# A change to a kernel

A Trainium2 kernel in raw Bass. Each change is traced through the code before it is run; then its result is given, and at the end why.

## The inputs

From the reference program:

~~~python
D_MODEL = 1024
BATCH = 1
SEQ = 256
DEPTH = 2
GRID_W = 64
CTX_LEN = 256
N_MIXERS = 3
CHUNK = 64
EPS = 1e-6
ALPHA = (2 * DEPTH) ** 0.25
BETA = (8 * DEPTH) ** -0.25
M_INNER = 2 * D_MODEL
M_HEADS = 4
M_DV = M_INNER // M_HEADS
M_DQK = M_DV // 2
M_CONV = 3
A_HEADS = 8
A_QLORA = 384
A_KVLORA = 256
A_DNOPE = 128
A_DROPE = 64
A_DV = 128
ROPE_BASE = 10000.0
Q_BLOCK = 128
G_HEADS = 4
G_DK = D_MODEL // (2 * G_HEADS)
G_DV = D_MODEL // G_HEADS
G_RANK = 16
G_TAU = 16.0
FFN_DIM = 2816
FFN_CONV = 3
D_MIX = D_MODEL
N_MIXERS_2 = 4
GROUP_W = D_MIX // N_MIXERS_2
N_PARTS = 10
D_IN = N_PARTS * GROUP_W
CONV_A_K = 31
DIFF_HEADS = 4
DIFF_DQK = GROUP_W // (2 * DIFF_HEADS)
DIFF_DV = 2 * DIFF_DQK
ROPE_HALF = DIFF_DQK // 2
CHUNK_2 = 128
SG_GROUPS = 4
SG_DIM = GROUP_W // SG_GROUPS
CONV_D_K = 3
D_FF = 4 * D_MODEL
_drawn_inputs = setup_inputs
def setup_inputs(seed=0):
    out = dict(first_inputs(seed))
    for name, value in second_inputs(seed + 1).items():
        if name != "x":
            out[name + "_2"] = value
    return out
def setup_inputs(seed=0):
    import zlib
    import numpy as np
    out = dict(_drawn_inputs(seed))
    spreads = {}
    factors = {'ada_b': 3.916,
     'ffn_conv_b': 8.0,
     'm_conv_b': 6.625,
     'm_norm_g': 8.0,
     'a_w_dq': 8.0,
     'a_q_norm': 8.0,
     'a_w_uq': 8.0,
     'a_w_dkv': 4.399,
     'a_kv_norm': 8.0,
     'a_w_ukv': 3.143,
     'a_w_out': 4.073,
     'conv_a_b_2': 8.0,
     'ln_a_g_2': 7.239,
     'ln_a_b_2': 64.0,
     'lam_q1_2': 3.938,
     'lam_k1_2': 5.672,
     'lam_q2_2': 8.0,
     'lam_k2_2': 8.0,
     'subln_g_2': 7.194,
     'sg_ln_g_2': 7.737,
     'sg_ln_b_2': 64.0,
     'sg_b_2': 7.562,
     'norm2_g_2': 3.477}
    for name, (base, spread) in spreads.items():
        noise = np.random.default_rng([zlib.crc32(name.encode()), seed]).standard_normal(out[name].shape)
        drawn = base * np.exp(spread * noise) if base else spread * noise
        out[name] = jnp.asarray(drawn.astype(out[name].dtype))
    for name, factor in factors.items():
        out[name] = (out[name] * factor).astype(out[name].dtype)
    return out
~~~

## The kernel

This version passes the check below. Parts that the changes do not touch are left out, as marked.

~~~python
import math
from contextlib import ExitStack
import numpy as np
import concourse.bass as bass
from concourse import mybir
F32 = mybir.dt.float32
F32R = mybir.dt.float32r
ALU = mybir.AluOpType
ACT = mybir.ActivationFunctionType
AX_X = mybir.AxisListType.X
P = 128
D = 1024
DT = D // P
CTX = 256
T = 512
LAT = slice(CTX, T)
# ... lines 17 to 19 left out
FFN_T = 22
MLA_H = 8
RING = 4
BANKS = 4
UNIT = 1024
LEAD = 2
# ... lines 26 to 38 left out
def rng(full):
    return slice(0, T) if full else LAT
# ... lines 41 to 43 left out
    def __init__(self, name, source, k_tiles, groups, full=True, token_major=False, freed_by="act", row0=0,
                 kc=None, order=None):
        self.name, self.source, self.k_tiles, self.groups = name, source, k_tiles, groups
        self.full, self.token_major, self.freed_by, self.row0 = full, token_major, freed_by, row0
        self.width = len(groups[0])
# ... lines 49 to 51 left out
        self.nch = len(self.chunks)
# ... lines 53 to 63 left out
def conv_taps():
    first = [(k, 0) for k in range(12)]
    both = [(k, j) for i in range(19) for k, j in ((i, 1), (12 + i, 0))]
    return first + both + [(k, 1) for k in range(19, 31)]
def plan():
# ... lines 69 to 76 left out
        for half in range(2):
# ... lines 78 to 96 left out
        full = l == 0
# ... lines 98 to 101 left out
        for half in range(2):
# ... lines 103 to 105 left out
    units, tiles, used, done = [], [], 0, 0
    free = {"act": 0, "dve": 0}
    for ph in out:
        ph.u0, ph.t0 = len(units), len(tiles)
        ph.free0 = free[ph.freed_by]
# ... lines 111 to 121 left out
    macs, mout = [], out[4].u0
    todo = [f for f in range(4 * ADA_LAYER) if f >= ADA0]
    for u, (ph, g, c, _, _) in enumerate(units):
# ... lines 125 to 131 left out
LIN, PHASES, UNITS, TILES, ADA_MACS = plan()
# ... lines 133 to 138 left out
def dotted_before(name):
    return sum(u < LIN[name].u0 for u, _ in ADA_MACS)
BLOCK_MACS = sum(f < 2 * ADA_LAYER for _, f in ADA_MACS)
# ... lines 142 to 148 stand in the diff
    for name, n in spec:
        out[name] = at
# ... lines 151 to 157 left out
V1, NV1 = columns(VEC1_SPEC)
# ... lines 159 to 166 left out
def two_stacks(nc, A):
    with ExitStack() as ctx:
# ... lines 169 to 171 left out
        def sem(name):
            if name not in sems:
                sems[name] = ctx.enter_context(nc.semaphore(name))
            return sems[name]
# ... lines 176 to 182 left out
        ones = sb("ones", [P, P])
        ident = sb("ident", [P, P])
        vec1 = sb("vec1", [P, NV1])
# ... lines 186 to 188 left out
        eps = sb("eps", [P, 1])
# ... lines 190 to 193 left out
        X = xv[:, 0:8 * T].rearrange("p (t n) -> p t n", n=T)
        TMP = xv[:, 8 * T:16 * T].rearrange("p (t n) -> p t n", n=T)
        V = xv[:, :].rearrange("p (s e) -> p s e", e=4 * T)
        MEAN, RSTD = TMP[:, 6], TMP[:, 7]
# ... lines 198 to 268 left out
        PS = ctx.enter_context(nc.psum_tensor("PS", [P, 8, T], F32))
# ... lines 270 to 272 left out
        def SQ(n):
            return TMP[:, 4 + n % 2]
# ... lines 275 to 302 left out
        def _(pool):
# ... lines 304 to 314 left out
            for h in range(NH):
                for i in range(8):
                    d, b = divmod(i, 4)
                    pool.wait_ge(sem("expw"), 8 * h + i + 1)
                    lo, hi = w_span(b)
# ... lines 320 to 336 left out
            pool.dma_start(X[:, :, 0:CTX], A["ctx2"]).then_inc(sem("ctx2_in"), 16)
# ... lines 338 to 343 left out
                                   A["sgb"][l, g:g + 1, :].broadcast_to([64, P])).then_inc(sem("mix_in"), 16)
            pool.wait_ge(sem("final"), 8)
# ... lines 346 to 352 stand in the diff
                    mm = pe.matmul(PS[:, q, :], ones[0:1, :], cond_row[:, q * T:(q + 1) * T], start=True, stop=True)
                mm.then_inc(sem("crow_mm"), 1)
# ... lines 355 to 365 left out
            def linear(name, hi, lo, ready=(), each=None, behind=None, between=None):
                ph = LIN[name]
                for what, value in ready:
                    pe.wait_ge(sem(what), value)
                r = rng(ph.full)
                for g in range(FRONT.get(name, 0), len(ph.groups)):
                    for c, ks in enumerate(ph.chunks):
                        u = ph.u0 + g * ph.nch + c
                        s = w_slot(u)
                        pe.wait_ge(sem("w_split"), u + 1)
                        for m in range(ph.tpg):
                            t = ph.t0 + g * ph.tpg + m
                            if c == 0 and t >= BANKS:
                                freed, n = TILES[t - BANKS]
                                pe.wait_ge(sem(f"free_{freed}"), n)
                            for kk, k in enumerate(ks):
                                if each and g == 0 and m == 0:
                                    pe.wait_ge(sem(each[0]), each[1] + k + 1)
                                if ph.token_major:
                                    at = slice(kk * ph.width, (kk + 1) * ph.width)
                                    pairs = [(hi(k)[:, m * P:(m + 1) * P], w_hi[:, s, at]),
                                             (hi(k)[:, m * P:(m + 1) * P], w_lo[:, s, at]),
                                             (lo(k)[:, m * P:(m + 1) * P], w_hi[:, s, at])]
                                    out = PS[:, t % BANKS, 0:ph.width]
                                else:
                                    at = slice(kk * ph.width + m * P, kk * ph.width + (m + 1) * P)
                                    pairs = [(w_hi[:, s, at], hi(k)), (w_hi[:, s, at], lo(k)), (w_lo[:, s, at], hi(k))]
                                    out = PS[:, t % BANKS, r]
                                for i, (a, b) in enumerate(pairs):
                                    mm = pe.matmul(out, a, b, start=(k == 0 and i == 0),
                                                   stop=(k == ph.k_tiles - 1 and i == 2))
                            if c == ph.nch - 1:
                                mm.then_inc(sem("tile_done"), 1)
                            elif m == ph.tpg - 1:
                                mm.then_inc(sem("unit_used"), 1)
                        if between:
                            between(g, c)
                    if behind:
                        behind(g)
# ... lines 405 to 432 left out
            def sum_squares(n, bank, cols, lhs, width):
                for i in range(n):
                    if i == 0:
                        if ncall[0] > 0:
                            pe.wait_ge(sem("var"), ncall[0])
                        ncall[0] += 1
                    nsq[0] += 1
                    pe.wait_ge(sem("sq_made"), nsq[0])
                    pe.matmul(PS[:, bank, cols], lhs, SQ(nsq[0] - 1)[:, 0:width], start=(i == 0), stop=(i == n - 1))\
                        .then_inc(sem("sq_used"), 1)
            def keep_busy(n):
                for _ in range(n):
# ... lines 445 to 464 stand in the diff
            mx = (lambda k: m_hi[:, k, :], lambda k: m_lo[:, k, :])
            heads = (hs_hi, lambda k: m_lo[:, k, :])
            hx = lambda full: (lambda k: h_hi[:, k, rng(full)], lambda k: h_lo[:, k, rng(full)])
            hid = lambda full: (lambda k: hid_hi[:, k, rng(full)], lambda k: hid_lo[:, k, rng(full)])
# ... lines 469 to 531 left out
            def turn_weights(h):
                for b in range(4):
# ... lines 534 to 537 left out
                    lo, _ = w_span(b)
# ... lines 539 to 578 left out
            def feed_forward(tag, full, n_h):
                mean, n = tag[0] == "f", 11 if tag[0] == "f" else 16
# ... lines 581 to 623 left out
            for i in range(16):
# ... lines 625 to 629 left out
                for s in range(4):
                    mm = pe.transpose(PS[:, 4 + i % 2, s * P:(s + 1) * P], TMP[:, i % 2, s * P:(s + 1) * P], ident[:])
                mm.then_inc(sem("att_t"), 1)
# ... lines 633 to 646 stand in the diff
                toks = range(4) if full else range(2, 4)
                slots = att_slots(full)
# ... lines 649 to 651 left out
                def z_tile(i):
                    g, m = divmod(i, 2)
                    pe.wait_ge(sem("free_act"), zp.free0 + i - 1)
# ... lines 655 to 669 left out
                    mm.then_inc(sem("xsum"), 1)
# ... lines 671 to 688 left out
                    pe.wait_ge(sem("var"), ncall[0])
# ... lines 690 to 696 left out
                    pe.wait_ge(sem("var"), ncall[0])
# ... lines 698 to 741 left out
                    pe.wait_ge(sem("sq_made"), nsq[0])
                    pe.matmul(PS[:, bank, r], drot[:, 1, :], SQ(nsq[0] - 1)[:, 0:n], start=True, stop=True)\
                        .then_inc(sem("sq_used"), 1)
# ... lines 745 to 812 left out
        def _(act):
            nsplit, nsq, nsd, chain = [0], [0], [0], [0]
            def split_to(n):
                while nsplit[0] < min(n, len(UNITS)):
                    u = nsplit[0]
                    s, w = w_slot(u), A["units_width"][u]
                    act.wait_ge(sem(f"raw_in{s}"), 16 * (u // RING + 1))
                    if u >= RING:
                        act.wait_ge(sem(UNITS[u - RING][3]), UNITS[u - RING][4])
                    act.activation(w_hi[:, s, 0:w], raw[:, s, 0:w], ACT.Copy).then_inc(sem("w_hi"), 1)
                    nsplit[0] += 1
            def phase(name, evacuate):
                ph = LIN[name]
                for g in range(len(ph.groups)):
                    split_to(ph.u0 + (g + 1) * ph.nch + LEAD)
                    for m in range(ph.tpg):
# ... lines 829 to 838 stand in the diff
                    act.wait_ge(sem("xsum"), xsum)
                else:
                    act.wait_ge(sem("sq_used"), nsq_after[nsd[0]])
                nsd[0] += 1
                act.activation(ap, PS[:, bank, cols], ACT.Ln, scale=1.0 / count, bias=eps[:]).then_inc(sem("var"), 1)
                act.wait_ge(sem("var"), nsd[0])
                act.activation(ap, ap, ACT.Exp, scale=-0.5).then_inc(sem("rstd"), 1)
            act.wait_ge(sem("consts_in"), 96)
            act.wait_ge(sem("eps"), 1)
# ... lines 848 to 869 left out
                act.wait_ge(sem("free_dve"), LIN["up"].free0 + i + 1)
# ... lines 871 to 920 left out
            def decays(h):
                for i in range(8):
                    d, b = divmod(i, 4)
                    lo, hi = w_span(b)
                    first = P if (d, b) == (1, 1) else 0
# ... lines 926 to 951 left out
            for h in range(NH):
# ... lines 953 to 960 left out
                for b in range(4):
                    lo, hi = w_span(b)
                    act.activation(WD[:, 0, lo:hi], WD[:, 0, lo:hi], ACT.Identity, scale=inv[:, 0, b:b + 1]).then_inc(sem("wscale"), 1)
# ... lines 964 to 971 left out
            split_to(LIN["mout"].u0 + LEAD)
            head_squares(3)
            head_norm(3)
# ... lines 975 to 999 stand in the diff
                act.wait_ge(sem("xn"), 8 * n + t + 1)
                act.activation(X[:, t, cols], X[:, t, cols], ACT.Identity, bias=bias).then_inc(sem("xb"), 1)
            def conv_ffn(tag, full, n):
                r = rng(full)
                for half in range(2):
                    ph = LIN[f"{tag}in{half}"]
                    split_to(ph.u0 + ph.nch + LEAD)
                    for f in range(11):
                        act.wait_ge(sem("free_dve"), ph.free0 + 2 * f + 1)
                        act.activation(TMP[:, 2 + f % 2, r], TMP[:, f % 2, r], ACT.Silu).then_inc(sem("sg"), 1)
                        split_to(ph.u0 + (f + 2) * ph.nch + LEAD)
                        act.wait_ge(sem("free_dve"), ph.free0 + 2 * f + 2)
                        act.activation(hid_hi[:, f, r], TMP[:, 4 + f % 2, r], ACT.Copy).then_inc(sem("hid_hi"), 1)
                        if half == 0 and f < 8:
# ... lines 1014 to 1020 stand in the diff
                    ph = LIN[f"{tag}in{half}"]
                    base = hid0[tag] + 16 * half
                    def hi(i):
                        act.wait_ge(sem("prod"), base - 44 + i + 1)
                        act.activation(hid_hi[:, i, r], TMP[:, 4 + i % 2, r], ACT.Copy).then_inc(sem("hid_hi"), 1)
                    def relu(i, t):
# ... lines 1027 to 1029 left out
                        act.activation(TMP[:, i % 2, r], PS[:, t % BANKS, r], ACT.Relu).then_inc(sem("free_act"), 1)
# ... lines 1031 to 1033 left out
                    hi(15)
                    if half == 0:
# ... lines 1036 to 1044 stand in the diff
                def evacuate(i, t):
                    act.wait_ge(sem("tile_done"), t + 1)
                    act.activation(aps(i), PS[:, t % BANKS, rng(full)], ACT.Copy).then_inc(sem("free_act"), 1)
                return evacuate
            phase("dkv", copy_to(lambda i: ckv[:, i, :]))
            for t in range(2):
                act.wait_ge(sem("free_act"), LIN["dkv"].free0 + t + 1)
# ... lines 1052 to 1078 left out
            def o_hi(h):
                act.wait_ge(sem("att_o"), h + 1)
                act.activation(h_hi[:, h, LAT], PS[:, 2 + h % 2, 0:CTX], ACT.Copy).then_inc(sem("o_hi"), 1)
            only_split("uqr")
            for i in range(16):
                act.wait_ge(sem("att_nb"), i + 1)
                c = 8 * (i % 2)
                act.activation(TMP[:, i % 2, :], PS[:, i % 2, :], ACT.Exp, bias=small[:, 8 + c:9 + c], scale=MLA_SCALE,
                               accum_out=small[:, 9 + c:10 + c]).then_inc(sem("att_e"), 1)
                if i:
# ... lines 1089 to 1102 stand in the diff
                    split_to(ph.u0 + min(g + 1, 4) * ph.nch + LEAD)
                    for t in (2 * g - 2, 2 * g - 1) if g else ():
                        act.wait_ge(sem("free_dve"), ph.free0 + t + 1)
                        square(X[:, t, r], T if full else CTX)
            def rms(n_h, full, chunk, par):
                r = rng(full)
                root(RSTD[:, r], 5, r, D, RMS_SUMS.get(n_h))
                h_tiles(n_h, full, chunk, par)
            item = [16]
# ... lines 1112 to 1122 stand in the diff
                slots = att_slots(full)
                base, att0 = item[0], 8 + 4 * l
# ... lines 1125 to 1152 left out
                    act.wait_ge(sem("sq_used"), nsq_after[nsd[0]])
                    nsd[0] += 1
                    act.activation(ap, PS[:, bank, r], ACT.Ln, scale=1.0 / count, bias=eps[:]).then_inc(sem("var"), 1)
                def root_exp(ap, k):
                    act.wait_ge(sem("var"), k)
                    act.activation(ap, ap, ACT.Exp, scale=-0.5).then_inc(sem("rstd"), 1)
# ... lines 1159 to 1238 left out
                for j in range(2):
# ... lines 1240 to 1242 left out
                    act.activation(TMP[:, (5 + j) % 4, r], conv[:, j, r], ACT.Silu, bias=vec2[:, b:b + 1],
                                   scale=vec2[:, g:g + 1]).then_inc(sem("conv_y"), 1)
# ... lines 1245 to 1253 left out
        def _(dve):
            nstep = [0]
            nsplit, nvar, chain, nmean, ny, natt, nmod = [0], [0], [0], [0], [0], [0], [0]
            dve.memset(eps[:], EPS).then_inc(sem("eps"), 1)
            def split_to(n):
                while nsplit[0] < min(n, len(UNITS)):
                    u = nsplit[0]
                    s, w = w_slot(u), A["units_width"][u]
                    dve.wait_ge(sem("w_hi"), u + 1)
                    dve.tensor_tensor(w_lo[:, s, 0:w], raw[:, s, 0:w], w_hi[:, s, 0:w].bitcast(F32), ALU.subtract)\
                        .then_inc(sem("w_split"), 1)
                    nsplit[0] += 1
                    for i, (at, f) in enumerate(ADA_MACS):
                        if at == u:
                            modulation_unit(i, f)
# ... lines 1269 to 1280 left out
            def chained():
                chain[0] += 1
                return chain[0]
# ... lines 1284 to 1289 left out
            def only_split(name):
                split_to(LIN[name].u0 + len(LIN[name].groups) * LIN[name].nch + LEAD)
            def rstd(added=False):
                nvar[0] += 1
                nmean[0] += added
                dve.wait_ge(sem("rstd"), nvar[0])
            def mean(count, cols):
                nmean[0] += 1
                dve.wait_ge(sem("xsum"), nmean[0])
                dve.tensor_scalar(MEAN[:, cols], PS[:, 4, cols], 1.0 / count, None, ALU.mult).then_inc(sem("dve_chain"), 1)
                dve.wait_ge(sem("dve_chain"), chained())
            def modulation(layer, lo, hi, nv=2, gains=()):
                par = layer % 2
# ... lines 1303 to 1318 left out
                        dve.tensor_scalar(scale, scale, 1.0, None, ALU.add).then_inc(sem("dve_chain"), 1)
                        dve.wait_ge(sem("dve_chain"), chained())
# ... lines 1321 to 1323 left out
                            dve.tensor_tensor(scale, scale, gain, ALU.mult).then_inc(sem("dve_chain"), 1)
                            dve.wait_ge(sem("dve_chain"), chained())
# ... lines 1326 to 1332 left out
                    dve.tensor_tensor(out, a, b, op).then_inc(sem("dve_chain"), 1)
                    dve.wait_ge(sem("dve_chain"), chained())
                for at, v in ((24, gain), (32, bias)):
                    dve.tensor_scalar(small[:, at:at + 8], v, ALPHA, None, ALU.mult).then_inc(sem("dve_chain"), 1)
                    dve.wait_ge(sem("dve_chain"), chained())
# ... lines 1338 to 1375 left out
                    dve.tensor_scalar(dst, src, taps[1], bias, ALU.mult, ALU.add).then_inc(sem("dve_chain"), 1)
                    dve.wait_ge(sem("dve_chain"), chained())
                else:
                    dve.tensor_scalar(dst, src, taps[1], None, ALU.mult).then_inc(sem("dve_chain"), 1)
                    dve.wait_ge(sem("dve_chain"), chained())
                dve.scalar_tensor_tensor(out=d[:, :, 1:], in0=s[:, :, 0:CTX - 1], scalar=taps[0], in1=d[:, :, 1:],
                                         op0=ALU.mult, op1=ALU.add).then_inc(sem("dve_chain"), 1)
                dve.wait_ge(sem("dve_chain"), chained())
# ... lines 1384 to 1388 left out
                    ins.then_inc(sem("dve_chain"), 1)
                    dve.wait_ge(sem("dve_chain"), chained())
            def col(vec, at):
                return vec[:, at:at + 1]
# ... lines 1393 to 1423 left out
                dve.tensor_scalar(gates[:, 4:6, :], gates[:, 2:4, :], -1.0, None, ALU.mult).then_inc(sem("dve_chain"), 1)
                dve.wait_ge(sem("dve_chain"), chained())
# ... lines 1426 to 1428 left out
                dve.tensor_scalar(gates[:, 2:4, :], gates[:, 2:4, :], 0.0, None, ALU.min).then_inc(sem("dve_chain"), 1)
                dve.wait_ge(sem("dve_chain"), chained())
                dve.tensor_tensor(gates[:, 2:4, :], gates[:, 2:4, :], gates[:, 4:6, :], ALU.subtract)\
                    .then_inc(sem("dve_chain"), 1)
                dve.wait_ge(sem("dve_chain"), chained())
# ... lines 1434 to 1436 left out
                        dve.tensor_tensor_scan(d, s, s, 0.0, op, ALU.bypass).then_inc(sem("dve_chain"), 1)
                        dve.wait_ge(sem("dve_chain"), chained())
                        return
                    dve.tensor_tensor_scan(d[:, 0:CTX][:, ::-1], s[:, 0:CTX][:, ::-1], s[:, 0:CTX][:, ::-1], 0.0, op, ALU.bypass)\
                        .then_inc(sem("dve_chain"), 1)
                    dve.wait_ge(sem("dve_chain"), chained())
                    dve.tensor_tensor_scan(d[:, LAT][:, ::-1], s[:, LAT][:, ::-1], s[:, LAT][:, ::-1], d[:, 0:1], op, ALU.bypass)\
                        .then_inc(sem("dve_chain"), 1)
                    dve.wait_ge(sem("dve_chain"), chained())
# ... lines 1446 to 1470 left out
            def head_weights(h):
                for i in range(8):
                    d, b = divmod(i, 4)
                    lo, hi = w_span(b)
                    first = P if (d, b) == (1, 1) else 0
# ... lines 1476 to 1484 left out
                    .then_inc(sem("dve_chain"), 1)
                dve.wait_ge(sem("dve_chain"), chained())
                dve.tensor_tensor(den, den, floor[:, :, :, h], ALU.max).then_inc(sem("dve_chain"), 1)
                dve.wait_ge(sem("dve_chain"), chained())
                dve.reciprocal(inv, den).then_inc(sem("inv"), 1)
                dve.wait_ge(sem("inv"), h + 1)
                for b in range(4):
                    lo, hi = w_span(b)
                    first = P if b == 1 else 0
# ... lines 1494 to 1514 left out
            split_to(LIN["mout"].u0 + 4)
            head_lo(3, (4, 5, 6, 7))
# ... lines 1517 to 1533 stand in the diff
                        dve.wait_ge(sem("sq_used"), sq0 + i)
                    n = r.stop - r.start
                    first = SQ(sq0)[:, 0:n] if i == 1 else RSTD[:, r]
# ... lines 1537 to 1542 stand in the diff
                    for c, v in halves(full):
# ... lines 1544 to 1551 stand in the diff
                if adds == "squares":
# ... lines 1553 to 1559 stand in the diff
                        ins = dve.scalar_tensor_tensor(out=h_lo[:, t, c], in0=TMP[:, t % 4, c], scalar=scalar(par, chunk, t, v),
                                                       in1=h_hi[:, t, c].bitcast(F32), op0=ALU.add, op1=ALU.subtract)
                    ins.then_inc(sem("h_lo"), 1)
# ... lines 1563 to 1582 stand in the diff
                                         op0=ALU.mult, op1=ALU.mult).then_inc(sem("xn"), 1)
            def conv_ffn(tag, layer, full):
                r = rng(full)
                for half in range(2):
                    ph = LIN[f"{tag}in{half}"]
                    base = hid0[tag] + 11 * half
                    def lo(f):
# ... lines 1590 to 1593 left out
                    for f in range(11):
# ... lines 1595 to 1597 left out
                        bias = col(vec1, V1["ffn_conv_b"] + layer * FFN_T + tile)
# ... lines 1599 to 1611 left out
                        dve.tensor_tensor(TMP[:, 4 + f % 2, r], TMP[:, 2 + f % 2, r], PS[:, (t + 1) % BANKS, r], ALU.mult)\
                            .then_inc(sem("free_dve"), 1)
                    lo(10)
# ... lines 1615 to 1629 stand in the diff
            only_split("dkv")
            only_split("dkr")
            rstd()
            def c_lo(i):
                dve.wait_ge(sem("c_hi"), i + 1)
                dst, src, hi = (ckv_lo, ckv, ckv_hi) if i < 2 else (cq_lo, cq, cq_hi)
                j = i if i < 2 else i - 2
                dve.tensor_tensor(dst[:, j, :], src[:, j, :], hi[:, j, :].bitcast(F32), ALU.subtract).then_inc(sem("c_lo"), 1)
            for t in range(2):
                dve.scalar_tensor_tensor(out=ckv[:, t, :], in0=ckv[:, t, :], scalar=col(vec1, V1["a_kv_norm"] + t),
                                         in1=RSTD, op0=ALU.mult, op1=ALU.mult).then_inc(sem("c_made"), 1)
# ... lines 1641 to 1645 left out
            for t in range(3):
                dve.scalar_tensor_tensor(out=cq[:, t, :], in0=cq[:, t, :], scalar=col(vec1, V1["a_q_norm"] + t),
                                         in1=MEAN[:, 0:CTX], op0=ALU.mult, op1=ALU.mult).then_inc(sem("c_made"), 1)
# ... lines 1649 to 1652 left out
            def rotate(i, n, n0, ap, table, bank):
# ... lines 1654 to 1656 left out
                dve.tensor_tensor(ap, ap, table[:, 0, :], ALU.mult).then_inc(sem("dve_chain"), 1)
                dve.wait_ge(sem("dve_chain"), chained())
                dve.tensor_tensor(ap, ap, tmp, ALU.add).then_inc(sem("roped"), 1)
# ... lines 1660 to 1665 stand in the diff
                dve.reciprocal(small[:, 11 + c:12 + c], small[:, 9 + c:10 + c]).then_inc(sem("dve_chain"), 1)
                dve.wait_ge(sem("dve_chain"), chained())
                dve.tensor_scalar(TMP[:, i % 2, :], TMP[:, i % 2, :], small[:, 11 + c:12 + c], None, ALU.mult)\
# ... lines 1669 to 1673 left out
            for i in range(16):
                c = 8 * (i % 2)
                dve.wait_ge(sem("att_s"), i + 1)
                dve.tensor_reduce(small[:, 10 + c:11 + c], PS[:, i % 2, :], AX_X, ALU.max).then_inc(sem("dve_chain"), 1)
                dve.wait_ge(sem("dve_chain"), chained())
                dve.tensor_scalar(small[:, 8 + c:9 + c], small[:, 10 + c:11 + c], -MLA_SCALE, None, ALU.mult)\
                    .then_inc(sem("att_nb"), 1)
# ... lines 1681 to 1698 stand in the diff
                h_tiles(n_h, full, par, chunk)
            def mlp(tag, full, par):
                r = rng(full)
                for half in range(2):
                    name = f"{tag}in{half}"
                    base = hid0[tag] + 16 * half
                    def lo(i):
# ... lines 1706 to 1719 left out
            for l in range(2):
# ... lines 1721 to 1734 left out
                taps, done, last = conv_taps(), [0], [0, 0]
# ... lines 1736 to 1738 left out
                        .then_inc(sem("dve_chain"), 1)
                    dve.wait_ge(sem("dve_chain"), chained())
# ... lines 1741 to 1757 left out
                    dve.tensor_tensor(ap, ap, drope[:, 0, :], ALU.mult).then_inc(sem("dve_chain"), 1)
                    dve.wait_ge(sem("dve_chain"), chained())
# ... lines 1760 to 1762 left out
                    dve.tensor_tensor(small[:, 52:53], small[:, 51:52], small[:, 50:51], ALU.subtract).then_inc(sem("dve_chain"), 1)
                    dve.wait_ge(sem("dve_chain"), chained())
                    dve.tensor_scalar(small[:, 53:54], small[:, 52:53], -lam_init, None, ALU.add).then_inc(sem("lam"), 1)
                    dve.tensor_scalar(small[:, 54:55], col(vec2, V2["subln_g_2"] + l), 1.0 - lam_init, None, ALU.mult)\
                        .then_inc(sem("dve_chain"), 1)
                    dve.wait_ge(sem("dve_chain"), chained())
# ... lines 1769 to 1773 left out
                        .then_inc(sem("dve_chain"), 1)
                    dve.wait_ge(sem("dve_chain"), chained())
                    dve.tensor_scalar(small[:, c + 4:c + 4 + 2 * nb], small[:, c:c + 2 * nb], -DIFF_SCALE, None, ALU.mult)\
                        .then_inc(sem("att_nb"), 1)
                def factors(i):
                    c, nb = 8 + 16 * (i % 2), len(slots[i][1])
                    dve.wait_ge(sem("att_e"), base + i + 1)
                    dve.reciprocal(small[:, c + 12:c + 12 + 2 * nb], small[:, c + 8:c + 8 + 2 * nb]).then_inc(sem("dve_chain"), 1)
                    dve.wait_ge(sem("dve_chain"), chained())
                    second = small[:, c + 12 + nb:c + 12 + 2 * nb]
# ... lines 1784 to 1821 left out
                for i in range(16):
# ... lines 1823 to 1853 left out
                    if i == 13:
                        rstd()
                        y_diff(0)
                        for j in range(2):
                            dve.wait_ge(sem("sg_mm"), 2 * l + j + 1)
                            bias = sgb[:, j, :].rearrange("p (c q) -> p c q", c=1).broadcast_to([P, n // P, P])
# ... lines 1860 to 1977 left out
~~~

## The check

Each version is built for the chip and then run in the instruction-level simulator with its race detector on. The run must end, and the outputs must be finite and agree with the reference within bounds. A version can fail by a data race, a semaphore race, a deadlock, NaN or inf, wrong values, a read of memory that it has not written, or a refusal by the build. The simulator fills memory that was never written with NaN and refuses most reads of bytes that still belong to an earlier tile.

## Change 1, to the kernel above

~~~diff
--- before.py
+++ after.py
@@ -142,7 +142,7 @@
 assert dotted_before("mout") + ADA0 >= ADA_LAYER and dotted_before("dkv") + ADA0 >= 2 * ADA_LAYER
 assert dotted_before("dkv") + ADA0 <= 3 * ADA_LAYER
 assert dotted_before("kv0") + ADA0 >= 3 * ADA_LAYER and dotted_before("kv1") == len(ADA_MACS)
-nsq_after = list(np.cumsum([8, 8, 2, 3, 8, 8] + [8, 2, 1, 2, 1, 8] * 2 + [8]).tolist())
+nsq_after = list(np.cumsum([8, 8, 2, 3, 16, 8] + [8, 2, 1, 2, 1, 8] * 2 + [8]).tolist())
 RMS_SUMS = {5: 7, 6: 8, 7: 11, 8: 12}
 def columns(spec):
     at, out = 0, {}
@@ -346,7 +346,7 @@
             pool.dma_start(A["out"], X[:, :, LAT]).then_inc(sem("out_done"), 16)
         @block.tensor
         def _(pe):
-            nsq, ncall, nacc = [0], [0], [0]
+            nsq, ncall, nacc, nln = [0], [0], [0], [0]
             def first_modulation():
                 pe.wait_ge(sem("crow_in0"), 16)
                 for q in range(4):
@@ -445,20 +445,35 @@
                     pe.matmul(PS[:, 7, 0:P], ones[:], ones[:], start=True, stop=True)
             def residual_product(name, hi, lo, full, mean, **more):
                 r = rng(full)
-                linear(name, hi, lo, **more)
                 if mean:
+                    n, width = nln[0], T if full else CTX
+                    def first_sum(g):
+                        if g == 1:
+                            pe.wait_ge(sem("tiles_added"), nacc[0] + 1)
+                            pe.matmul(PS[:, 4, r], ones[:], MEAN[:, r], start=True, stop=True).then_inc(sem("shift_sum"), 1)
+                    linear(name, hi, lo, behind=first_sum, **more)
+                    nln[0] += 1
                     nacc[0] += 7
+                    nsq[0] += 8
                     pe.wait_ge(sem("tiles_added"), nacc[0])
-                    pe.matmul(PS[:, 4, r], ones[:], MEAN[:, r], start=True, stop=True).then_inc(sem("xsum"), 1)
-                    sum_squares(8, 5, r, ones[:], T if full else CTX)
+                    pe.matmul(PS[:, 4, r], ones[:], MEAN[:, r], start=True, stop=False)
+                    pe.wait_ge(sem("var"), ncall[0])
+                    ncall[0] += 1
+                    pe.wait_ge(sem("sq_used"), nsq[0] - 1)
+                    pe.matmul(PS[:, 5, r], ones[:], RSTD[:, r], start=True, stop=False)
+                    pe.wait_ge(sem("free_dve"), LIN[name].free0 + 8)
+                    pe.matmul(PS[:, 4, r], ones[:], X[:, 7, r], start=False, stop=True).then_inc(sem("xsum"), 1)
+                    pe.wait_ge(sem("sq_made"), nsq[0])
+                    pe.matmul(PS[:, 5, r], ones[:], SQ(nsq[0] - 1)[:, 0:width], start=False, stop=True).then_inc(sem("sq_used"), 1)
                 else:
+                    linear(name, hi, lo, **more)
                     pe.wait_ge(sem("var"), ncall[0])
                     ncall[0] += 1
                     nsq[0] += 8
                     pe.wait_ge(sem("sq_used"), nsq[0])
                     pe.matmul(PS[:, 5, r], ones[:], RSTD[:, r], start=True, stop=True).then_inc(sem("xsum"), 1)
                 if name != "g1out1":
-                    keep_busy(({True: 14, False: 9} if mean else {True: 14, False: 7})[full])
+                    keep_busy(({True: 14, False: 8} if mean else {True: 14, False: 7})[full])
             pe.wait_ge(sem("cond"), 1)
             first_modulation()
             h0 = (lambda k: h0_hi[:, k, :], lambda k: h0_lo[:, k, :])
@@ -633,14 +648,17 @@
                 if i and i % 2 == 0:
                     mla_values(i // 2 - 1)
             mla_values(7)
+            nsq[0] += 8
             residual_product("aout", *hl, False, True, ready=[("o_lo", 8)])
             feed_forward("f1", False, 3)
             item = [16]
             for l in range(2):
                 full = l == 0
                 if l == 0:
-                    sum_squares(8, 5, slice(0, T), ones[:], T)
-                    keep_busy(14)
+                    pe.wait_ge(sem("var"), ncall[0])
+                    pe.matmul(PS[:, 5, 0:CTX], ones[:], RSTD[:, 0:CTX], start=True, stop=True)
+                    sum_squares(8, 5, LAT, ones[:], CTX)
+                    keep_busy(12)
                 linear(f"kv{l}", *hx(True), each=("h_lo", 8 * (4 + 2 * l)))
                 r, n = rng(full), (T if full else CTX)
                 zp, wo = LIN[f"z{l}"], LIN[f"wo{l}"]
@@ -829,10 +847,10 @@
                         evacuate(g * ph.tpg + m, ph.t0 + g * ph.tpg + m)
             def only_split(name):
                 split_to(LIN[name].u0 + len(LIN[name].groups) * LIN[name].nch + LEAD)
-            def square(ap, width):
+            def square(ap, width, bias=0.0):
                 if nsq[0] >= 2:
                     act.wait_ge(sem("sq_used"), nsq[0] - 1)
-                act.activation(SQ(nsq[0])[:, 0:width], ap, ACT.Square).then_inc(sem("sq_made"), 1)
+                act.activation(SQ(nsq[0])[:, 0:width], ap, ACT.Square, bias=bias).then_inc(sem("sq_made"), 1)
                 nsq[0] += 1
             def root(ap, bank, cols, count, xsum=None):
                 if xsum:
@@ -975,25 +993,39 @@
             split_to(LIN["mout"].u0 + 4)
             head_hi(3, (4, 5, 6, 7))
             silu_rows(1)
-            only_split("mout")
-            def ln_squares(full, n):
-                r = rng(full)
+            def centred(name, full, n, following=None):
+                ph, r, width = LIN[name], rng(full), T if full else CTX
+                for g in range(3):
+                    split_to(ph.u0 + (g + 1) * ph.nch + LEAD)
                 for t in range(8):
-                    act.wait_ge(sem("xc"), 8 * n + t + 1)
-                    square(X[:, t, r], T if full else CTX)
-                root(RSTD[:, r], 5, r, D)
-            def h_tiles(n_h, full, chunk, par):
+                    if t == 6:
+                        split_to(ph.u0 + 4 * ph.nch + LEAD)
+                    if t < 4:
+                        act.wait_ge(sem("xp"), 4 * n + t + 1)
+                    else:
+                        act.wait_ge(sem("free_dve"), ph.free0 + t + 1)
+                    square(X[:, t, r], width)
+                act.wait_ge(sem("xsum"), n + 1)
+                act.activation(TMP[:, 1, r], PS[:, 4, r], ACT.Square, scale=1.0 / D).then_inc(sem("d2"), 1)
+                if following:
+                    split_to(LIN[following].u0 + RING - 1)
+                act.wait_ge(sem("lvar"), n + 1)
+                nsd[0] += 1
+                act.activation(RSTD[:, r], RSTD[:, r], ACT.Ln, bias=eps[:]).then_inc(sem("var"), 1)
+                act.wait_ge(sem("var"), nsd[0])
+                act.activation(RSTD[:, r], RSTD[:, r], ACT.Exp, scale=-0.5).then_inc(sem("rstd"), 1)
+            def h_tiles(n_h, full, chunk, par, following=None):
                 for t in range(8):
+                    if following and t == 2:
+                        split_to(LIN[following].u0 + RING)
                     act.wait_ge(sem("h_made"), 8 * n_h + t + 1)
                     for i, (c, v) in enumerate(halves(full)):
                         ins = act.activation(h_hi[:, t, c], TMP[:, t % 4, c], ACT.Identity,
                                              bias=mod[:, par, 8 * chunk + t, v:v + 1])
                     ins.then_inc(sem("h_hi"), 1)
-            def layer_norm(n, full, n_h, chunk, par, following=None):
-                if following:
-                    split_to(LIN[following].u0 + RING)
-                ln_squares(full, n)
-                h_tiles(n_h, full, chunk, par)
+            def layer_norm(name, n, full, n_h, chunk, par, following=None):
+                centred(name, full, n, following)
+                h_tiles(n_h, full, chunk, par, following)
                 if following:
                     split_to(LIN[following].u0 + RING + 1)
             def residual_bias(n, t, cols, bias):
@@ -1014,7 +1046,8 @@
                             residual_bias(n, f, r, small[:, 32 + f:33 + f])
                     if half:
                         act.preload_act_table_set(LN_EXP)
-                    only_split(f"{tag}out{half}")
+                    else:
+                        only_split(f"{tag}out0")
             def mlp(tag, full):
                 r = rng(full)
                 for half in range(2):
@@ -1036,9 +1069,9 @@
                         only_split(f"{tag}out0")
                     else:
                         squares_behind(f"{tag}out1", full)
-            layer_norm(0, True, 1, 3, 0, "f0in0")
+            layer_norm("mout", 0, True, 1, 3, 0, "f0in0")
             conv_ffn("f0", True, 0)
-            layer_norm(1, True, 2, 0, 1, "dkv")
+            layer_norm("f0out1", 1, True, 2, 0, 1, "dkv")
             for t in range(8):
                 residual_bias(1, t, LAT, small[:, 32 + t:33 + t])
             def copy_to(aps, full=True):
@@ -1089,14 +1122,18 @@
                     att_copy(i - 1)
                 if i >= 3 and i % 2:
                     o_hi((i - 3) // 2)
+                if i == 1:
+                    act.wait_ge(sem("ctx2_in"), 16)
+                if i % 2:
+                    square(X[:, i // 2, 0:CTX], CTX)
             att_copy(15)
             o_hi(7)
-            only_split("aout")
-            layer_norm(2, False, 3, 3, 1)
+            layer_norm("aout", 2, False, 3, 3, 1)
             conv_ffn("f1", False, 2)
-            ln_squares(False, 3)
+            centred("f1out1", False, 3)
             for t in range(8):
-                residual_bias(3, t, LAT, vec1[:, V1["ln_b"] + 24 + t:V1["ln_b"] + 25 + t])
+                act.wait_ge(sem("xn"), 24 + t + 1)
+                square(X[:, t, LAT], CTX, vec1[:, V1["ln_b"] + 24 + t:V1["ln_b"] + 25 + t])
             def squares_behind(name, full):
                 ph, r = LIN[name], rng(full)
                 for g in range(5):
@@ -1112,11 +1149,6 @@
             for l in range(2):
                 full = l == 0
                 r, n = rng(full), (T if full else CTX)
-                if l == 0:
-                    act.wait_ge(sem("ctx2_in"), 16)
-                    act.wait_ge(sem("xb"), 32)
-                    for t in range(8):
-                        square(X[:, t, :], T)
                 rms(4 + 2 * l, True, 0, l)
                 phase(f"kv{l}", copy_to(lambda i: z[:, 6 + i, :]))
                 zp, wo = LIN[f"z{l}"], LIN[f"wo{l}"]
@@ -1517,17 +1549,28 @@
             dve.wait_ge(sem("x_in"), 16)
             dve.tensor_scalar(X[:, :, :], X[:, :, :], ALPHA, None, ALU.mult).then_inc(sem("dve_chain"), 1)
             dve.wait_ge(sem("dve_chain"), chained())
-            nacc = [0]
+            nacc, nln = [0], [0]
             def residual(name, full, par, chunk, adds=None):
                 r = rng(full)
-                sq0 = nsq_after[nvar[0]] - 8
-                def add_tile(i):
-                    dve.wait_ge(sem("free_dve"), LIN[name].free0 + i + 1)
-                    if i > 1:
-                        dve.wait_ge(sem("tiles_added"), nacc[0])
-                    first = X[:, 0, r] if i == 1 else MEAN[:, r]
-                    dve.tensor_tensor(MEAN[:, r], first, X[:, i, r], ALU.add).then_inc(sem("tiles_added"), 1)
+                sq0, n_ln, done = nsq_after[nvar[0]] - 8, nln[0], LIN[name].free0
+                nln[0] += adds == "tiles"
+                def sum_tiles(first, second):
+                    dve.tensor_tensor(MEAN[:, r], first, second, ALU.add).then_inc(sem("tiles_added"), 1)
                     nacc[0] += 1
+                    dve.wait_ge(sem("tiles_added"), nacc[0])
+                def shifted():
+                    dve.wait_ge(sem("shift_sum"), n_ln + 1)
+                    dve.tensor_scalar(TMP[:, 0, r], PS[:, 4, r], 1.0 / (2 * P), None, ALU.mult).then_inc(sem("dve_chain"), 1)
+                    dve.wait_ge(sem("dve_chain"), chained())
+                    for j in range(4, 8):
+                        dve.tensor_tensor(X[:, j, r], X[:, j, r], TMP[:, 0, r], ALU.subtract).then_inc(sem("presub"), 1)
+                    dve.wait_ge(sem("free_dve"), done + 4)
+                    for j in range(4):
+                        dve.tensor_tensor(X[:, j, r], X[:, j, r], TMP[:, 0, r], ALU.subtract).then_inc(sem("xp"), 1)
+                    dve.wait_ge(sem("xp"), 4 * n_ln + 4)
+                    sum_tiles(X[:, 0, r], X[:, 1, r])
+                    for j in (2, 3):
+                        sum_tiles(MEAN[:, r], X[:, j, r])
                 def add_square(i):
                     dve.wait_ge(sem("sq_made"), sq0 + i + 1)
                     if i > 1:
@@ -1537,6 +1580,10 @@
                     dve.tensor_tensor(RSTD[:, r], first, SQ(sq0 + i)[:, 0:n], ALU.add)\
                         .then_inc(sem("sq_used"), 2 if i == 1 else 1)
                 def evacuate(i, t):
+                    if adds == "tiles" and i == 4:
+                        shifted()
+                    if adds == "tiles" and i >= 4:
+                        dve.wait_ge(sem("presub"), 4 * n_ln + i - 3)
                     dve.wait_ge(sem("tile_done"), t + 1)
                     if LIN[name].free0 + i >= 8:
                         dve.wait_ge(sem("free_dve"), LIN[name].free0 + i)
@@ -1544,8 +1591,14 @@
                         ins = dve.scalar_tensor_tensor(out=X[:, i, c], in0=PS[:, t % BANKS, c], scalar=scalar(par, chunk, i, v),
                                                        in1=X[:, i, c], op0=ALU.mult, op1=ALU.add)
                     ins.then_inc(sem("free_dve"), 1)
-                    if adds == "tiles" and i:
-                        add_tile(i)
+                    if adds == "tiles" and i == 1:
+                        dve.wait_ge(sem("free_dve"), done + 2)
+                        sum_tiles(X[:, 0, r], X[:, 1, r])
+                    if adds == "tiles" and 4 <= i < 7:
+                        dve.wait_ge(sem("free_dve"), done + i + 1)
+                        sum_tiles(MEAN[:, r], X[:, i, r])
+                        for j in (2 * i - 7, 2 * i - 6):
+                            add_square(j)
                     if adds == "squares" and i > 2:
                         add_square(i - 2)
                 phase(name, evacuate)
@@ -1553,7 +1606,7 @@
                     add_square(6)
                     add_square(7)
             residual("mout", True, 0, 2, "tiles")
-            def h_tiles(n_h, full, par, chunk):
+            def h_tiles(n_h, full, par, chunk, n_ln=None, following=None):
                 def lo(t):
                     dve.wait_ge(sem("h_hi"), 8 * n_h + t + 1)
                     for c, v in halves(full):
@@ -1563,20 +1616,32 @@
                 for t in range(8):
                     if t >= 4:
                         dve.wait_ge(sem("h_lo"), 8 * n_h + t - 3)
+                    if n_ln is not None:
+                        dve.wait_ge(sem("xd"), 8 * n_ln + t + 1)
                     for c, v in halves(full):
                         ins = dve.scalar_tensor_tensor(out=TMP[:, t % 4, c], in0=X[:, t, c], scalar=scalar(par, chunk + 1, t, v),
                                                        in1=RSTD[:, c], op0=ALU.mult, op1=ALU.mult)
                     ins.then_inc(sem("h_made"), 1)
                     if t:
                         lo(t - 1)
+                    if n_ln is not None and t < 6:
+                        less_mean(t + 2, rng(full))
+                    if following and t == 2:
+                        split_to(LIN[following].u0 + RING)
                 lo(7)
-            def centred(full, following=None):
+            def less_mean(t, r):
+                dve.tensor_tensor(X[:, t, r], X[:, t, r], MEAN[:, r], ALU.subtract).then_inc(sem("xd"), 1)
+            def centred(full, n_ln, following=None):
                 r = rng(full)
                 mean(D, r)
-                for t in range(8):
-                    dve.tensor_tensor(X[:, t, r], X[:, t, r], MEAN[:, r], ALU.subtract).then_inc(sem("xc"), 1)
+                less_mean(0, r)
+                dve.wait_ge(sem("d2"), n_ln + 1)
+                dve.wait_ge(sem("sq_used"), nsq_after[nvar[0]])
+                dve.scalar_tensor_tensor(out=RSTD[:, r], in0=PS[:, 5, r], scalar=1.0 / D, in1=TMP[:, 1, r],
+                                         op0=ALU.mult, op1=ALU.subtract).then_inc(sem("lvar"), 1)
                 if following:
-                    split_to(LIN[following].u0 + RING)
+                    split_to(LIN[following].u0 + RING - 1)
+                less_mean(1, r)
                 rstd()
             def residual_scale(t, cols, gain):
                 dve.scalar_tensor_tensor(out=X[:, t, cols], in0=X[:, t, cols], scalar=gain, in1=RSTD[:, cols],
@@ -1615,15 +1680,15 @@
                     dve.wait_ge(sem("xb"), 8 if full else 24)
                     residual(f"{tag}out{half}", full, layer, 5, "tiles" if half else None)
             affine(0, 3, 0, 2)
-            centred(True, "f0in0")
-            h_tiles(1, True, 0, 3)
+            centred(True, 0, "f0in0")
+            h_tiles(1, True, 0, 3, 0, "f0in0")
             split_to(LIN["f0in0"].u0 + RING + 1)
             conv_ffn("f0", 0, True)
             modulation(1, 0, 16)
             modulation(1, 16, 48, 1)
             affine(1, 0, 8, 2)
-            centred(True, "dkv")
-            h_tiles(2, True, 1, 0)
+            centred(True, 1, "dkv")
+            h_tiles(2, True, 1, 0, 1, "dkv")
             split_to(LIN["dkv"].u0 + RING + 1)
             for t in range(8):
                 residual_scale(t, LAT, small[:, 24 + t:25 + t])
@@ -1660,6 +1725,14 @@
             for i in range(5):
                 rotate(i, 5, 0, kr[:, LAT] if i == 4 else qr[:, i, :], arope, 4)
             dve.wait_ge(sem("roped"), 5)
+            def context_square(t):
+                sq0 = nsq_after[3]
+                dve.wait_ge(sem("sq_made"), sq0 + t + 1)
+                if t > 1:
+                    dve.wait_ge(sem("sq_used"), sq0 + t)
+                first = SQ(sq0)[:, 0:CTX] if t == 1 else RSTD[:, 0:CTX]
+                dve.tensor_tensor(RSTD[:, 0:CTX], first, SQ(sq0 + t)[:, 0:CTX], ALU.add)\
+                    .then_inc(sem("sq_used"), 2 if t == 1 else 1)
             def mla_probs(i):
                 c = 8 * (i % 2)
                 dve.wait_ge(sem("att_e"), i + 1)
@@ -1681,18 +1754,27 @@
                 mla_probs(i)
                 if i >= 3 and i % 2:
                     o_lo((i - 3) // 2)
+                    context_square(i // 2)
             o_lo(7)
             dve.wait_ge(sem("xb"), 16)
             residual("aout", False, 1, 2, "tiles")
             affine(1, 3, 16, 1)
-            centred(False)
-            h_tiles(3, False, 1, 3)
+            centred(False, 2)
+            h_tiles(3, False, 1, 3, 2)
             conv_ffn("f1", 1, False)
             dve.wait_ge(sem("vec2_in"), 16)
             modulation(2, 0, 48, gains=(V2["norm1_g_2"], V2["norm2_g_2"]))
-            centred(False)
+            centred(False, 3)
+            for t in range(2, 8):
+                less_mean(t, LAT)
             for t in range(8):
+                dve.wait_ge(sem("xd"), 24 + t + 1)
                 residual_scale(t, LAT, col(vec1, V1["ln_g"] + 24 + t))
+            for t in range(8):
+                dve.wait_ge(sem("sq_made"), nsq_after[nvar[0]] - 8 + t + 1)
+                dve.tensor_scalar(X[:, t, LAT], X[:, t, LAT], col(vec1, V1["ln_b"] + 24 + t), None, ALU.add)\
+                    .then_inc(sem("xb2"), 1)
+            dve.wait_ge(sem("xb2"), 8)
             def rms(n_h, full, par, chunk):
                 r = rng(full)
                 rstd(n_h > 4)
~~~

### Trace

1. Hunks in order.
   - The fifth increment in `nsq_after` goes from 8 to 16.
   - PE gains `nln`.
   - `residual_product` gains an early sum into bank 4 (`shift_sum`). Its final sums in banks 4 and 5 are each split in two.
   - PE at l=0 sums RSTD's context half, then eight LAT squares.
   - ACT `square` takes a bias. `ln_squares` becomes `centred`, with `xp`, `d2` and `lvar`, writing TMP[1] and RSTD.
   - Weight splits move. Eight context squares enter the attention loop. The `xb` 32 wait goes.
   - DVE `residual` gains `shifted` (TMP[0], `presub`, `xp`). `less_mean` (`xd`) is spread over `h_tiles`.
   - DVE gains `context_square` and a final bias add (`xb2`).

2. Counts. The cumulative list becomes 8, 16, 18, 21, 37, 45, 53. `context_square` uses `sq0 = nsq_after[3]` = 21 for squares 21..28. At aout, `nvar` is 4 after mout, f0out1, ckv and cq, so `sq0` = 37-8 = 29. PE adds 8 before the aout call and 8 inside it: 21+8+8 = 37. These agree.

3. `tiles_added` in one layer norm. Tile 1 gives 1, `shifted` gives 3 (total 4), and tiles 4, 5, 6 give 3 (total 7). PE's `first_sum` waits for `nacc+1`, evaluated before `nacc[0] += 7`. The final wait is for 7 more, so it matches. The sum covers tiles 0..6, and PE adds X[7] after `free_dve` reaches `free0 + 8`.

4. Can MEAN be overwritten while PE reads it for `shift_sum`? DVE's next MEAN write is in `shifted`, behind `dve.wait_ge(sem("shift_sum"), n_ln + 1)`, which the matmul raises on completion. Bank 4 is rewritten by PE only after `tiles_added` 7, later than DVE's chained read of bank 4. This closes.

5. The shift. The divisor is 2*P = 256, the channels of tiles 0 and 1. It is subtracted from X[4..7] before their residual add and from X[0..3] after `free_dve` `done + 4`. Every channel of a token loses the same amount, so layer norm is unchanged. The evacuation of tile i waits for `presub` at 4n+i-3: 4n+1 for i=4 and 4n+4 for i=7. The values are right.

6. Squares for mout. `add_square(1)` waits for `sq_made` 2 and raises `sq_used` to 2. At i=4 squares 1 and 2 are added, at i=5 squares 3 and 4, at i=6 squares 5 and 6. Square 4 needs X[4] (`free_dve` 5) and `sq_used` 3, both available by the end of i=4. Square 6 needs `free_dve` 7, raised in evacuation 6 before the adds, and `sq_used` 5 from i=5. Square 7 needs `sq_used` 6. PE waits for 7, reads RSTD, then SQ(7), and raises it to 8. No cycle appears here.

7. Does the weight split at t==6 lock up? The shape is eight tiles in four groups. ACT holds the last split until after square 5. Square 5 needs evacuation 5 and `add_square(3)`, both in DVE's group 2. If DVE's phase follows ACT's printed pattern, its split to `u0 + 4*nch + LEAD` follows that group, so ACT reaches t==6 first. DVE's `phase` body is left out. ACT's first three splits need units of group 2 used. PE reaches those after `first_sum`, which needs only evacuation 1. No deadlock shows.

8. The following splits. Unit f0+2 needs f0-2 used. Unit f0+3 (RING) needs f0-1 used and is split at t==2 on ACT before the `h_made` wait. DVE splits it after `lo(1)`, and `h_hi` for tile 1 is already issued. RING+1 stays after the h tiles. These pair.

9. PSUM groups. Banks 4 and 5 each hold one open group, closed by `stop=True` on its last matmul. The Trainium skill's PSUM page says `first_mm` clears only its own bank, so interleaving two banks is sound. `keep_busy` uses bank 7. At l=0, the context matmul and then the LAT groups share bank 5. The later start clears bits, not data, and the context group is complete.

10. Is RSTD's context half kept until l=0? aout, f1 and their norms use LAT only, and the printed `conv_ffn` touches TMP[0..5]. PE's read is later than `sq_used` 37, so it follows `context_square(7)`. Whether attention's transposed copies or the rotation use TMP[4], TMP[5] or TMP[7] stands in left-out lines.

11. Attention loop order. ACT issues context square t at i=2t+1, and DVE adds t=1..7 at i=3..15. At i=3 DVE already waits for `o_hi(0)` in `o_lo`, and ACT issues the square just after that. Square 2 at i=5 waits for `sq_used` 22; `context_square(1)` gives 23. No cycle. ACT waits for `ctx2_in` at i=1; the pool's wait before that DMA is left out.

12. `centred` on DVE. `mean` overwrites MEAN after `xsum`, later than PE's reads. `less_mean(0)` follows the square of X[0], whose `sq_made` DVE has consumed. `lvar` waits for `d2` and the last `sq_used`, so PE has read RSTD and ACT has read X[7]. RSTD = PS5/D - (PS4/D)², the variance. ACT adds eps in Ln and then takes exp(-0.5·). PE reuses bank 5 only after `var`, which follows `lvar`, so DVE's read is covered.

13. `xd` counts. Tiles 0 and 1 come in `centred`, 2..7 in `h_tiles` at t<6, and for n=3 in the explicit loop: eight per norm. Waits 8n+t+1 are met, with tile t+2 issued after tile t.

14. Bank 4 after `xsum`. DVE runs `dve.tensor_scalar(MEAN[:, cols], PS[:, 4, cols]...)` and ACT runs `act.activation(TMP[:, 1, r], PS[:, 4, r], ACT.Square...)`, each released by the same `xsum`. Nothing orders them. The same PSUM page says a ScalarE read with a VectorE read of one bank × quadrant collides on silicon. Both are reads, so no bytes depend on their order. Whether the simulator's detector counts a read against a read is not decided by the printed lines. This is the open risk.

15. TMP[0] and TMP[1] as scratch. In f0out1, TMP[0]'s last Silu read precedes DVE's product through `sg`. In aout, the probabilities are read by transposes ahead of the `tile_done` DVE has waited for. TMP[1] is written by ACT after `xsum`, and DVE's `lvar` read precedes `h_tiles` rewriting it. This closes.

16. The last norm. DVE scales (`xn` 25..32), ACT squares X+bias using a [P,1] column, and DVE adds the bias after `sq_made` 45+t+1 (`nvar` is 6, 53-8 = 45). `xb2` 8 closes the write before `rms` reads X. Printed `xb` waits are 8, 16 and 24, with three rounds of 8 still produced. No printed line waits for the removed `xc`, or for `xb` 32.

17. Weighing. All counts, orders and values traced agree. The riskiest new access is the unordered ACT/DVE pair of reads on bank 4. It changes no data, and the writer is ordered before both by `xsum`. The next risk is the context squares in TMP[4..5] during attention, partly out of view. The forecast is a pass, with the bank conflict as the main alternative.

Verdict before the run: it passes the check (chance of passing: 68 in 100).

### Result

The version failed with a data race.

~~~text
PsumBankConflict: PSUM bank conflict (core 0): Activation READ(PS) and the earlier DVE READ(PS) both use PSUM bank 4, partitions 0-31, and nothing orders them: the earlier instruction is DVE instruction #552 and engine Activation is only synchronized with DVE instructions through #546.
Prior Instruction I-19203 : DVE TensorScalarPtr wait:S[xsum]>=1 out=[dt.float32@xv_set+7168:[[8192, 128], [1, 512]]] in=[dt.float32@PS_set+2048:[[4096, 128], [1, 512]], 0.0009765625] op0=AluOpType.mult reverse0=False op1=AluOpType.bypass reverse1=False apply_transpose=False is_tensor_scalar_addr=False is_scalar_tensor_tensor=False is_tensor_tensor_scan=False negate_second_output=False  update:S[dve_chain]++1
Current Instruction I-15335 : ACT Activation wait:S[xsum]>=1 out=[dt.float32@xv_set+4608:[[8192, 128], [1, 512]]] in=[dt.float32@PS_set+2048:[[4096, 128], [1, 512]], 0, 0.0009765625, 0] func=ActivationFunctionType.Square  update:S[d2]++1
~~~

## Trying a fix

Step 14 found it: offset 2048 in PS is bank 4, DVE #552 writes MEAN (7168), ACT writes TMP[:, 1] (4608), both released only by xsum>=1. An order between these reads is needed; the existing d2 wait supplies it in every norm if moved before mean.

~~~diff
--- before.py
+++ after.py
@@ -1634,7 +1634,7 @@
             def centred(full, n_ln, following=None):
                 r = rng(full)
+                dve.wait_ge(sem("d2"), n_ln + 1)
                 mean(D, r)
                 less_mean(0, r)
-                dve.wait_ge(sem("d2"), n_ln + 1)
                 dve.wait_ge(sem("sq_used"), nsq_after[nvar[0]])
                 dve.scalar_tensor_tensor(out=RSTD[:, r], in0=PS[:, 5, r], scalar=1.0 / D, in1=TMP[:, 1, r],
~~~

ACT raises d2 on completing its bank 4 read, before its following split and before it waits for lvar, so DVE can wait there without a cycle. All four norms share the line, and no count or address changes. PE's later writes still follow both reads through lvar and var. The remaining risk is a fault hidden behind this first stop, above all the context squares in TMP[4], TMP[5] and RSTD during attention, where left-out lines may use the same bytes. Chance of passing: 77 in 100.

The patched version passed the check.

The run confirms that DVE's wait for `d2`, placed before `mean(D, r)`, clears the bank 4 conflict, and that no fault that the check reports was hidden behind it; the patched version was not run on a chip. The patch cures the fault. It gives up the overlap of the mean and `less_mean(0, r)` with ACT's square of the bank. All four norms share the mended line, and the printed lines show no other place to mend.

## Why change 1 failed

The rule is in the message and in the Trainium skill's PSUM page: two different engines must not touch one bank × quadrant at once, read against read included. That page reports `PSUM_COLLISION`, status 1004 and wrong data in colliding reads. Both reads wait for `xsum` alone, so they may overlap on a chip. Before the change, DVE's mean was the only read of bank 4 in a layer norm, because ACT's `ln_squares` and `root` took X and bank 5.

The trace in hindsight. Step 14 named the exact pair and "Nothing orders them", then argued "Both are reads, so no bytes depend on their order" and left the detector's treatment undecided. That applies an ordinary data-race test to a PSUM bank. The page it cited says that a ScalarE read with a VectorE read raises the error and returns wrong data, so harmlessness was assumed against the cited source. The result files this PSUM bank conflict under data races, though the check's list does not name it.

Step 17 repeated the error with "It changes no data", and forecast a pass over a pair already found to be unordered. The printed `mean(D, r)` before the `d2` wait, beside ACT's `xsum` wait, was enough to see a bank conflict that a chip can meet. That the check reports read against read is shown by the run.

The recounts in steps 2, 3, 6, 13 and 16 hold. The other worry, the context squares in TMP[4] and TMP[5], is not altered by the repair, and the patched version passed the simulator.

To carry over. When a change gives a second engine a read of a PSUM bank in the same quadrant, find the waits that order the two reads themselves. A shared wait on the matmul that wrote the bank does not, and unordered read against read is a bank conflict.
